# A change to a kernel

A Trainium2 kernel in Tile. Each change is traced through the code before it is run; then its result is given, and at the end why.

## The inputs

From the reference program:

~~~python
D_MODEL = 1024
BATCH = 1
SEQ = 512
DEPTH = 2
N_A_LAYERS = DEPTH // 2
N_B_LAYERS = DEPTH - N_A_LAYERS
CONV_WIDTH = 31
HEAD_DIM = 64
N_HEADS = D_MODEL // HEAD_DIM
N_KV_HEADS = N_HEADS // 4
GROUP = N_HEADS // N_KV_HEADS
WINDOW = 128
BLOCK = 128
N_BUCKETS = 32
MAX_DISTANCE = 128
D_FF = -(-8 * D_MODEL // (3 * 256)) * 256
EPS = 1e-6
NEG_INF = -1e30
kernel_name = "yoco_conformer_swa_sink_hybrid"
_drawn_inputs = setup_inputs
def setup_inputs(seed: int = 0) -> dict:
    key = jax.random.key(seed)
    ks = jax.random.split(key, 24)
    f32 = jnp.float32
    D, HD, KVD = D_MODEL, N_HEADS * HEAD_DIM, N_KV_HEADS * HEAD_DIM
    nrm = lambda k, shape, scale: jax.random.normal(k, shape, f32) * scale
    gain = lambda k, shape: 1.0 + 0.05 * jax.random.normal(k, shape, f32)
    return {
        "x": jax.random.normal(ks[0], (BATCH, SEQ, D), f32),
        "norm_mix": gain(ks[1], (DEPTH, D)),
        "norm_ffn": gain(ks[2], (DEPTH, D)),
        "conv_w_pw1": nrm(ks[3], (N_A_LAYERS, D, 2 * D), D ** -0.5),
        "conv_b_pw1": nrm(ks[4], (N_A_LAYERS, 2 * D), 0.02),
        "conv_w_dw": nrm(ks[5], (N_A_LAYERS, CONV_WIDTH, D), CONV_WIDTH ** -0.5),
        "conv_b_dw": nrm(ks[6], (N_A_LAYERS, D), 0.02),
        "conv_ln_g": gain(ks[7], (N_A_LAYERS, D)),
        "conv_ln_b": nrm(ks[8], (N_A_LAYERS, D), 0.02),
        "conv_w_pw2": nrm(ks[9], (N_A_LAYERS, D, D), D ** -0.5),
        "conv_b_pw2": nrm(ks[10], (N_A_LAYERS, D), 0.02),
        "norm_kv": gain(ks[11], (D,)),
        "w_kv": nrm(ks[12], (D, 2 * KVD), D ** -0.5),
        "w_q": nrm(ks[13], (N_B_LAYERS, D, HD), D ** -0.5),
        "w_o": nrm(ks[14], (N_B_LAYERS, HD, D), HD ** -0.5),
        "sinks": nrm(ks[15], (N_B_LAYERS, N_HEADS), 0.5),
        "rel_bias": nrm(ks[16], (N_BUCKETS, N_HEADS), 0.5),
        "ffn_w_up": nrm(ks[17], (DEPTH, D, 2 * D_FF), D ** -0.5),
        "ffn_w_down": nrm(ks[18], (DEPTH, D_FF, D), D_FF ** -0.5),
        "norm_final": gain(ks[19], (D,)),
    }
def setup_inputs(seed=0):
    import zlib
    import numpy as np
    out = dict(_drawn_inputs(seed))
    spreads = {}
    factors = {'conv_b_pw1': 3.659, 'conv_ln_b': 4.162, 'norm_kv': 4.739, 'sinks': 8.0}
    for name, (base, spread) in spreads.items():
        noise = np.random.default_rng([zlib.crc32(name.encode()), seed]).standard_normal(out[name].shape)
        drawn = base * np.exp(spread * noise) if base else spread * noise
        out[name] = __import__('jax').numpy.asarray(drawn.astype(out[name].dtype))
    for name, factor in factors.items():
        out[name] = (out[name] * factor).astype(out[name].dtype)
    return out
~~~

## The kernel

This version passes the check below.

~~~python
from contextlib import ExitStack
import numpy as np
import concourse.bass as bass
import concourse.tile as tile
from concourse import mybir
from concourse.masks import make_identity
from concourse._compat import with_exitstack
F32 = mybir.dt.float32
F32R = mybir.dt.float32r
AF = mybir.ActivationFunctionType
ALU = mybir.AluOpType
PSUM = bass.MemoryType.PSUM
DRAM = bass.MemoryType.DRAM
P = 128
D = 1024
S = 512
FF = 2816
KT = D // P
FT = FF // P
TAPS = 31
PAD = TAPS - 1
NH = 16
HD = 64
NBLK = S // P
BAND = 2 * P
NBUCKET = 32
EPS = 1e-6
NEG = -1e30
HALVES0 = ((0, 8), (8, 11))
HALVES1 = ((0, 6), (6, 11))
CONV0 = ((0, 14, 17),) * 6 + ((0, 12, 19), (16, 0, 15))
FULL = {("pw1", ct) for ct in range(KT)}
CONV1 = ((0, 18, 13),) * 8
RATE = 2.3
DIAGS = 1
Q_HEADS = [g * 8 + s * 4 + j for g in range(2) for j in range(4) for s in range(2)]
HEAD_COLS = np.concatenate([np.arange(h * HD, (h + 1) * HD) for h in Q_HEADS])
PARAM_COLS = {}
_c = 0
for _n, _k in (("mix0", 8), ("mix1", 8), ("ffn0", 8), ("ffn1", 8), ("b1", 16), ("bdw", 8),
               ("lng", 8), ("lnb", 8), ("b2", 8), ("kv", 8), ("fin", 8)):
    PARAM_COLS[_n] = _c
    _c += _k
NPARAM = _c
def chunk_plan():
    plan = []
    def pw2():
        for g in range(2):
            for kp in range(KT // 2):
                plan.append(("pw2", kp, g))
    def ffn(layer, lo, hi):
        for pair in range(lo, hi):
            for half in range(2):
                for which in range(2):
                    plan.append(("up", layer, pair, half, which))
        for g in range(2):
            for kp in range(lo, hi):
                plan.append(("down", layer, kp, g))
    for ct in range(KT):
        plan.append(("pw1", ct))
        plan.append(("pw1", KT + ct))
    for _ in range(2):
        pw2()
        ffn(0, *HALVES0[0])
    ffn(0, *HALVES0[1])
    for part in range(2):
        for half in range(2):
            plan.append(("kv", part, half))
    for g in range(2):
        for kp in range(KT // 2):
            plan.append(("q", kp, g))
    for part in range(2):
        for g in range(2):
            for kp in range(2):
                plan.append(("o", part * 2 + kp, g))
    ffn(1, *HALVES1[0])
    ffn(1, *HALVES1[1])
    return plan
PLAN = chunk_plan()
CHUNKS = list(dict.fromkeys(PLAN))
CHUNK_AT = {c: i for i, c in enumerate(CHUNKS)}
def lay_weights(w):
    out = np.empty((len(CHUNKS), P, 1024), np.float32)
    q = w["w_q"][0][:, HEAD_COLS]
    o = w["w_o"][0][HEAD_COLS, :]
    for i, c in enumerate(CHUNKS):
        if c[0] == "pw1":
            t = w["conv_w_pw1"][0][:, c[1] * P:(c[1] + 1) * P].reshape(KT, P, P)
        elif c[0] in ("kv", "up"):
            if c[0] == "kv":
                src, half, col = w["w_kv"], c[2], c[1] * 256
            else:
                src, half, col = w["ffn_w_up"][c[1]], c[3], c[4] * FF + c[2] * 256
            t = src[half * 512:(half + 1) * 512, col:col + 256].reshape(4, P, 256)
        else:
            src = {"pw2": w["conv_w_pw2"][0], "q": q, "o": o}.get(c[0])
            if src is None:
                src = w["ffn_w_down"][c[1]]
            kp, g = c[-2], c[-1]
            t = src[kp * 256:(kp + 1) * 256, g * 512:(g + 1) * 512].reshape(2, P, 512)
        out[i].reshape(P, t.shape[0], t.shape[2])[...] = t.transpose(1, 0, 2)
    return out
def lay_params(w):
    vecs = {
        "mix0": w["norm_mix"][0], "mix1": w["norm_mix"][1],
        "ffn0": w["norm_ffn"][0], "ffn1": w["norm_ffn"][1],
        "b1": w["conv_b_pw1"][0], "bdw": w["conv_b_dw"][0],
        "lng": w["conv_ln_g"][0], "lnb": w["conv_ln_b"][0],
        "b2": w["conv_b_pw2"][0], "kv": w["norm_kv"], "fin": w["norm_final"],
    }
    return np.concatenate([vecs[n].reshape(-1, P) for n in PARAM_COLS]).T.copy()
def band_onehot():
    dist = np.arange(128)
    half = NBUCKET // 2
    ratio = np.log(np.maximum(dist, 1).astype(np.float32) / half) / np.float32(np.log(128 / half))
    large = np.minimum(half + (ratio * (NBUCKET - half)).astype(np.int32), NBUCKET - 1)
    bucket = np.where(dist < half, dist, large)
    t = np.zeros((NBUCKET + 1, 3 * P), np.float32)
    t[NBUCKET, :] = 1.0
    for j in range(128, 256):
        t[NBUCKET, j] = 0.0
        t[bucket[255 - j], j] = 1.0
    return t
@with_exitstack
def hybrid_trunk(ctx: ExitStack, tc: tile.TileContext, xT, W, prm_in, wdw_in, sinks, relb, onehot, outT):
    nc = tc.nc
    cpool = ctx.enter_context(tc.tile_pool(name="const", bufs=1))
    quads = ctx.enter_context(tc.tile_pool(name="quads", bufs=11))
    wpool = ctx.enter_context(tc.tile_pool(name="wts", bufs=3))
    tmp = ctx.enter_context(tc.tile_pool(name="tmp", bufs=5))
    small = ctx.enter_context(tc.tile_pool(name="small", bufs=4))
    ps = ctx.enter_context(tc.tile_pool(name="ps", bufs=8, space=PSUM))
    dpool = ctx.enter_context(tc.tile_pool(name="dram", bufs=1, space=DRAM))
    ctr = [0]
    def uid(s):
        ctr[0] += 1
        return f"{s}{ctr[0]}"
    def bank():
        return ps.tile([P, 512], F32, tag="bank", name=uid("bank"))
    def quad(dt=F32R):
        return quads.tile([P, 4, 512], dt, tag="quad", name=uid("quad"))
    def temp():
        return tmp.tile([P, 512], F32, tag="tmp", name=uid("tmp"))
    def f32(ap):
        return ap.bitcast(F32)
    stream = {"dma": 0, "split": 0, "use": 0}
    raws, splits = {}, {}
    DMA_AHEAD, SPLIT_AHEAD = 6, 2
    lo_engine = [nc.vector]
    def load(upto):
        while stream["dma"] < min(len(PLAN), upto):
            i = stream["dma"]
            r = wpool.tile([P, 1024], F32, tag="raw", name=uid("raw"), bufs=4)
            nc.sync.dma_start(r, W[CHUNK_AT[PLAN[i]]])
            raws[i] = r
            stream["dma"] += 1
    def advance():
        u = stream["use"]
        load(u + DMA_AHEAD)
        while stream["split"] < min(len(PLAN), u + SPLIT_AHEAD):
            i = stream["split"]
            r = raws.pop(i)
            stream["split"] += 1
            if PLAN[i] in FULL:
                splits[i] = (r, None)
                continue
            hi = wpool.tile([P, 1024], F32R, tag="whi", name=uid("whi"))
            lo = wpool.tile([P, 1024], F32R, tag="wlo", name=uid("wlo"))
            nc.scalar.copy(hi, r)
            lo_engine[0].tensor_sub(lo, r, f32(hi))
            splits[i] = (hi, lo)
    background = []
    rate = [0]
    def tick(n):
        while n > 0 and background:
            if next(background[0], "end") == "end":
                background.pop(0)
            else:
                n -= 1
    def flush():
        tick(1 << 30)
    due = [0.0]
    def get(*key):
        advance()
        due[0] += rate[0]
        tick(int(due[0]))
        due[0] -= int(due[0])
        i = stream["use"]
        assert PLAN[i] == key, (PLAN[i], key)
        stream["use"] += 1
        hi, lo = splits.pop(i)
        n = {"pw1": 8, "kv": 4, "up": 4}.get(key[0], 2)
        sh = dict(a=n)
        return tuple(w and w.rearrange("p (a b) -> p a b", **sh) for w in (hi, lo))
    def mm3(out, w, x, start, stop):
        nc.tensor.matmul(out, w[0], x[0], start=start, stop=False)
        nc.tensor.matmul(out, w[0], x[1], start=False, stop=False)
        nc.tensor.matmul(out, w[1], x[0], start=False, stop=stop)
    class Act:
        def __init__(self, n, w=512):
            self.per = 2048 // w
            self.q = [tuple(quads.tile([P, self.per, w], F32R, tag="quad", name=uid("quad")) for _ in range(2))
                      for _ in range(-(-n // self.per))]
        def __getitem__(self, i):
            a, b = self.q[i // self.per]
            return a[:, i % self.per, :], b[:, i % self.per, :]
    h = [cpool.tile([P, 512], F32, tag=f"h{i}", name=f"h{i}") for i in range(KT)]
    prm = cpool.tile([P, NPARAM], F32, tag="prm", name="prm")
    nc.sync.dma_start(prm, prm_in)
    nc.sync.dma_start(h[0], xT[0])
    load(1)
    for i in range(1, KT):
        nc.sync.dma_start(h[i], xT[i])
        if i == 3:
            load(2)
    wdw = cpool.tile([P, KT, TAPS], F32, tag="wdw", name="wdw")
    nc.sync.dma_start(wdw, wdw_in)
    ident = cpool.tile([P, P], F32, tag="ident", name="ident")
    make_identity(nc, ident)
    ones_c = cpool.tile([P, 1], F32, tag="ones_c", name="ones_c")
    nc.gpsimd.memset(ones_c, 1.0)
    ones_m = cpool.tile([P, P], F32, tag="ones_m", name="ones_m")
    nc.gpsimd.memset(ones_m, 1.0)
    mean_m = cpool.tile([P, P], F32, tag="mean_m", name="mean_m")
    nc.gpsimd.memset(mean_m, 1.0 / D)
    mhalf = cpool.tile([P, 4], F32, tag="mhalf", name="mhalf")
    nc.gpsimd.memset(mhalf, -0.5)
    def col(name, i):
        c = PARAM_COLS[name] + i
        return prm[:, c:c + 1]
    warm = small.tile([P, 4], F32, tag="warm", name="warm")
    nc.scalar.copy(warm, mhalf)
    ALL = slice(0, S)
    HALF = (slice(0, 256), slice(256, 512))
    class Rms:
        def __init__(self, bc, tok=ALL, eng=None):
            self.acc = None
            self.bc, self.tok, self.w = bc, tok, tok.stop - tok.start
            self.eng = eng or nc.gpsimd
            self.stage = 0
        def add(self, t):
            sq = temp()[:, 0:self.w]
            nc.scalar.square(sq, t)
            if self.acc is None:
                self.acc = sq
            else:
                self.eng.tensor_add(sq, self.acc, sq)
                self.acc = sq
        def step1(self):
            if self.stage:
                return
            self.stage = 1
            n = self.w // P
            st = bank()
            for i in range(n):
                nc.tensor.matmul(st[:, i:i + 1], self.acc[:, i * P:(i + 1) * P], ones_c, start=True, stop=True)
            ms = small.tile([P, 4], F32, tag="ms", name=uid("ms"))
            nc.vector.tensor_scalar(ms[:, 0:n], st[:, 0:n], 1.0 / D, EPS, op0=ALU.mult, op1=ALU.add)
            self.rs = small.tile([P, 4], F32, tag="rs", name=uid("rs"))
            nc.gpsimd.tensor_tensor(self.rs[:, 0:n], ms[:, 0:n], mhalf[:, 0:n], op=ALU.pow)
            self.diag = temp()[:, 0:self.w]
            nc.vector.tensor_mul(self.diag.rearrange("p (n q) -> p n q", n=n),
                                 ident.unsqueeze(1).to_broadcast([P, n, P]),
                                 self.rs[:, 0:n].unsqueeze(2).to_broadcast([P, n, P]))
        def step2(self):
            self.step1()
            if self.stage == 2:
                return self.bc[:, self.tok]
            self.stage = 2
            pb = bank()[:, 0:self.w]
            nc.tensor.matmul(pb, ones_m, self.diag, start=True, stop=True)
            nc.scalar.copy(self.bc[:, self.tok], pb)
            return self.bc[:, self.tok]
    def new_bc():
        return tmp.tile([P, 512], F32, tag="rsbc", name=uid("rsbc"), bufs=2)
    def split_scaled(dst, src, g):
        nc.scalar.mul(dst[0], src, g)
        nc.vector.scalar_tensor_tensor(dst[1], src, g, f32(dst[0]), op0=ALU.mult, op1=ALU.subtract)
    def split(dst, src):
        nc.scalar.copy(dst[0], src)
        nc.vector.tensor_sub(dst[1], src, f32(dst[0]))
    def cut(pair, tok):
        return pair[0][:, tok], pair[1][:, tok]
    def down_group(keys, act_of, banks, on_step=None):
        nk = len(keys)
        for ci, (key, kts) in enumerate(keys):
            whi, wlo = get(*key)
            order = [(k, m) for k in range(2) for m in range(4)]
            if ci == nk - 1:
                order = [(k, m) for m in range(4) for k in range(2)]
            for k, m in order:
                sl = slice(m * P, (m + 1) * P)
                mm3(banks[m], (whi[:, k, sl], wlo[:, k, sl]), act_of(kts + k),
                    ci == 0 and k == 0, ci == nk - 1 and k == 1)
                if on_step is not None and ci < nk - 1 and m == 3:
                    on_step()
            if on_step is not None and ci == nk - 1:
                on_step()
                on_step()
    def ffn_part(layer, part, xg, tok, rms, on_h=None):
        lo, hi = (HALVES0, HALVES1)[layer][part]
        w = tok.stop - tok.start
        hid = Act(2 * (hi - lo), w)
        for pair in range(lo, hi):
            banks = [bank()[:, 0:w] for _ in range(4)]
            for half in range(2):
                for which in range(2):
                    whi, wlo = get("up", layer, pair, half, which)
                    order = [(k, m) for k in range(4) for m in range(2)]
                    if half == 1:
                        order = [(k, m) for m in range(2) for k in range(4)]
                    for k, m in order:
                        sl = slice(m * P, (m + 1) * P)
                        mm3(banks[which * 2 + m], (whi[:, k, sl], wlo[:, k, sl]), cut(xg[half * 4 + k], tok),
                            half == 0 and k == 0, half == 1 and k == 3)
                    if half == 0 and which == 1:
                        rms.step1()
            rs_bc = rms.step2()
            for m in range(2):
                t1, t2 = temp()[:, 0:w], temp()[:, 0:w]
                nc.vector.tensor_mul(t1, banks[m], rs_bc)
                nc.scalar.activation(t1, t1, AF.Silu)
                nc.vector.tensor_mul(t2, banks[2 + m], rs_bc)
                nc.gpsimd.tensor_mul(t2, t1, t2)
                split(hid[2 * (pair - lo) + m], t2)
        for g in range(2):
            banks = [bank()[:, 0:w] for _ in range(4)]
            down_group([(("down", layer, kp, g), 2 * (kp - lo)) for kp in range(lo, hi)],
                       lambda kt: hid[kt], banks)
            for m in range(4):
                t = h[g * 4 + m][:, tok]
                nc.vector.tensor_add(t, banks[m], t)
                if on_h is not None:
                    on_h(g * 4 + m)
    class Next:
        def __init__(self, gains, x=None, bc=None, tok=ALL):
            self.gains, self.tok = gains, tok
            self.x, self.rms = x, None
            self.bc = bc
        def on_h(self, i):
            if self.x is None:
                self.x = {self.gains[0]: Act(KT)}
            if self.rms is None:
                self.bc = new_bc() if self.bc is None else self.bc
                self.rms = Rms(self.bc, self.tok)
            g = self.gains[0]
            split_scaled(cut(self.x[g][i], self.tok), h[i][:, self.tok], col(g, i))
            self.rms.add(h[i][:, self.tok])
        def later(self):
            for g in self.gains[1:]:
                self.x[g] = Act(KT)
                for i in range(KT):
                    split_scaled(self.x[g][i], h[i], col(g, i))
                    yield
    r0 = Rms(new_bc())
    xr = Act(KT)
    xg = [q[:, i, :] for q in (quad(F32), quad(F32)) for i in range(4)]
    for i in range(KT):
        nc.vector.tensor_scalar(xg[i], h[i], col("mix0", i), None, op0=ALU.mult)
        split(xr[i], xg[i])
        if i == 0:
            advance()
    for i in range(KT):
        r0.add(h[i])
    with tc.tile_pool(name="conv", bufs=2) as cv:
        a_pad = []
        def pw1(ct):
            pa, pg = bank(), bank()
            def project(out, w, tok):
                for k in range(KT):
                    if w[1] is None:
                        nc.tensor.matmul(out[:, tok], w[0][:, k, :], xg[k][:, tok], start=k == 0, stop=k == KT - 1)
                    else:
                        mm3(out[:, tok], (w[0][:, k, :], w[1][:, k, :]), cut(xr[k], tok), k == 0, k == KT - 1)
            if ct < KT - 1:
                project(pa, get("pw1", ct), ALL)
                project(pg, get("pw1", KT + ct), ALL)
                flush()
                gate(ct, pa, pg, ALL)
            else:
                wa, wg = get("pw1", ct), get("pw1", KT + ct)
                flush()
                for tok in HALF:
                    qa, qg = (pa, pg) if tok.start == 0 else (bank(), bank())
                    project(qa, wa, tok)
                    project(qg, wg, tok)
                    gate(ct, qa, qg, tok)
                    if tok.start == 0:
                        yield
        def gate(ct, pa, pg, tok):
            w = tok.stop - tok.start
            if tok.start == 0:
                a = cv.tile([P, PAD + S], F32, tag=f"apad{ct}", name=uid("apad"), bufs=1)
                nc.gpsimd.memset(a[:, 0:PAD], 0.0)
                a_pad.append(a)
            a = a_pad[ct][:, PAD + tok.start:PAD + tok.stop]
            sig, ta = temp()[:, 0:w], temp()[:, 0:w]
            rs_bc = r0.step2()[:, tok]
            nc.vector.tensor_mul(sig, pg[:, tok], rs_bc)
            nc.vector.tensor_mul(ta, pa[:, tok], rs_bc)
            nc.scalar.activation(sig, sig, AF.Sigmoid, bias=col("b1", KT + ct))
            nc.vector.scalar_tensor_tensor(a, ta, col("b1", ct), sig, op0=ALU.add, op1=ALU.mult)
        dwhi = cv.tile([P, KT * TAPS], F32R, tag="dwhi", name="dwhi", bufs=1)
        dwlo = cv.tile([P, KT * TAPS], F32R, tag="dwlo", name="dwlo", bufs=1)
        neg_mean = cpool.tile([P, P], F32, tag="neg_mean", name="neg_mean")
        nc.gpsimd.memset(neg_mean, -1.0 / P)
        split((dwhi, dwlo), wdw.rearrange("p a b -> p (a b)"))
        last_dg = [quads.tile([P, CONV0[KT - 1][0], P], F32R, tag="quad", name=uid("dgq")) for _ in range(2)]
        def prebuild():
            n = CONV0[KT - 1][0]
            for j in range(0, n, 4):
                w = min(4, n - j)
                i = (KT - 1) * TAPS + j
                for dst, src in zip(last_dg, (dwhi, dwlo)):
                    nc.vector.tensor_mul(dst[:, j:j + w, :], ident.unsqueeze(1).to_broadcast([P, w, P]),
                                         f32(src[:, i:i + w]).unsqueeze(2).to_broadcast([P, w, P]))
        def diag(ct, j):
            if ct == KT - 1:
                return [q[:, j, :] for q in last_dg]
            pair = []
            for nm, src in (("dhi", dwhi), ("dlo", dwlo)):
                t = cv.tile([P, P], F32R, tag=nm, name=uid(nm), bufs=DIAGS)
                i = ct * TAPS + j
                nc.scalar.mul(t, ident, f32(src[:, i:i + 1]))
                pair.append(t)
            return pair
        W2 = 256
        class Conv:
            def __init__(self, ct, hf, n_pe, n_pool, n_dve):
                assert n_pe + n_pool + n_dve == TAPS
                self.a = a_pad[ct][:, hf * W2:(hf + 1) * W2 + PAD]
                self.ct, self.n_pe, self.n_pool = ct, n_pe, n_pool
            def tap(self, j):
                return wdw[:, self.ct, j:j + 1]
            def main(self, shift):
                a, n_pool = self.a, self.n_pool
                taps_d = list(range(self.n_pe + n_pool, TAPS))
                nd = len(taps_d)
                self.c = [cv.tile([P, W2], F32, tag=f"c{e}", name=uid("c")) for e in range(2)]
                self.acc, pi = None, 0
                for i, j in enumerate(taps_d):
                    while pi * nd < n_pool * (i + 1):
                        jp = self.n_pe + pi
                        pr = cv.tile([P, W2], F32, tag="pr", name=uid("pr"), bufs=4)
                        nc.scalar.mul(pr, a[:, jp:jp + W2], self.tap(jp))
                        if self.acc is not None:
                            nc.gpsimd.tensor_add(pr, self.acc, pr)
                        self.acc = pr
                        pi += 1
                    src, ci = a[:, j:j + W2], self.c[i % 2]
                    if i == 0:
                        nc.vector.tensor_scalar(ci, src, self.tap(j), col("bdw", self.ct), op0=ALU.mult, op1=ALU.add)
                    elif i == 1 and shift is None:
                        nc.vector.tensor_scalar(ci, src, self.tap(j), None, op0=ALU.mult)
                    else:
                        nc.vector.scalar_tensor_tensor(ci, src, self.tap(j), shift if i == 1 else ci,
                                                       op0=ALU.mult, op1=ALU.add)
                    if i == 0 and self.n_pe:
                        self.ax = [cv.tile([P, PAD + W2], F32R, tag=f"a{e}", name=uid("ax"), bufs=1) for e in range(2)]
                        split(self.ax, a)
                        self.dg = [diag(self.ct, k) for k in range(self.n_pe)]
                    yield
            def finish(self, yt):
                c, acc = self.c, self.acc
                if self.n_pe:
                    pc = bank()[:, 0:W2]
                    for j in range(self.n_pe):
                        mm3(pc, self.dg[j], cut(self.ax, slice(j, j + W2)), j == 0, j == self.n_pe - 1)
                    nc.vector.tensor_add(c[0], c[0], c[1])
                    if acc is not None:
                        nc.vector.tensor_add(c[0], acc, c[0])
                    nc.vector.tensor_add(yt, pc, c[0])
                else:
                    nc.gpsimd.tensor_add(c[0], c[0], acc)
                    nc.gpsimd.tensor_add(yt, c[0], c[1])
        class Half:
            def __init__(self, hf):
                self.hf = hf
                self.y = quads.tile([P, KT, W2], F32, tag="quad", name=uid("y"))
                self.sum = self.sqsum = self.shift = None
            def accumulate(self, name, acc, t, eng):
                if acc is None:
                    return t
                r = cv.tile([P, W2], F32, tag=name, name=uid(name))
                eng.tensor_add(r, acc, t)
                return r
            def main(self, ct, counts):
                self.cv = Conv(ct, self.hf, *counts)
                yield from self.cv.main(self.shift)
            def finish(self, ct):
                yt = self.y[:, ct, :]
                self.cv.finish(yt)
                if ct == 0:
                    return
                if ct == 1:
                    y0 = self.y[:, 0, :]
                    pm = bank()[:, 0:W2]
                    nc.tensor.matmul(pm, neg_mean, y0, start=True, stop=True)
                    self.shift = cv.tile([P, W2], F32, tag="shift", name=uid("shift"), bufs=1)
                    nc.scalar.copy(self.shift, pm)
                    nc.vector.tensor_add(y0, y0, self.shift)
                    nc.vector.tensor_add(yt, yt, self.shift)
                    self.sum = y0
                    self.sqsum = cv.tile([P, W2], F32, tag="sqsum", name=uid("sqsum"))
                    nc.scalar.square(self.sqsum, y0)
                sq = temp()[:, 0:W2]
                nc.scalar.square(sq, yt)
                last = ct == KT - 1
                self.sum = self.accumulate("ysum", self.sum, yt, nc.vector if last else nc.gpsimd)
                self.sqsum = self.accumulate("sqsum", self.sqsum, sq, nc.vector)
            def norm(self):
                bg = self.hf > 0
                st = bank()
                for n in range(2):
                    for e, src in enumerate((self.sum, self.sqsum)):
                        c = 2 * e + n
                        nc.tensor.matmul(st[:, c:c + 1], src[:, n * P:(n + 1) * P], ones_c, start=True, stop=True)
                mv = small.tile([P, 4], F32, tag="mv", name=uid("mv"))
                nc.vector.tensor_scalar(mv, st[:, 0:4], 1.0 / D, None, op0=ALU.mult)
                m2 = small.tile([P, 2], F32, tag="m2", name=uid("m2"))
                nc.vector.tensor_mul(m2, mv[:, 0:2], mv[:, 0:2])
                var = small.tile([P, 2], F32, tag="var", name=uid("var"))
                nc.vector.scalar_tensor_tensor(var, mv[:, 2:4], EPS, m2, op0=ALU.add, op1=ALU.subtract)
                if bg:
                    yield
                rr = small.tile([P, 4], F32, tag="rr", name=uid("rr"))
                nc.gpsimd.tensor_tensor(rr[:, 0:2], var, mhalf[:, 0:2], op=ALU.pow)
                nc.vector.tensor_mul(rr[:, 2:4], mv[:, 0:2], rr[:, 0:2])
                if bg:
                    yield
                dg = temp()
                nc.vector.tensor_mul(dg.rearrange("p (n q) -> p n q", n=4),
                                     ident.unsqueeze(1).to_broadcast([P, 4, P]),
                                     rr.unsqueeze(2).to_broadcast([P, 4, P]))
                if bg:
                    yield
                pb = bank()
                nc.tensor.matmul(pb, ones_m, dg, start=True, stop=True)
                if bg:
                    yield
                self.z = z = Act(KT, 256)
                for i in range(KT):
                    t = temp()[:, 0:256]
                    nc.vector.tensor_mul(t, self.y[:, i, :], pb[:, 0:256])
                    nc.vector.tensor_sub(t, t, pb[:, 256:512])
                    nc.scalar.activation(t, t, AF.Silu, scale=col("lng", i), bias=col("lnb", i))
                    split(z[i], t)
                    yield
        def pw2(z, nxt):
            for g in range(2):
                banks = [bank()[:, 0:256] for _ in range(4)]
                down_group([(("pw2", kp, g), 2 * kp) for kp in range(KT // 2)], lambda kt: z[kt], banks)
                for m in range(4):
                    i = g * 4 + m
                    t = h[i][:, nxt.tok]
                    nc.vector.scalar_tensor_tensor(t, banks[m], col("b2", i), t, op0=ALU.add, op1=ALU.add)
                    nxt.on_h(i)
        h0 = Half(0)
        rate[0] = 7
        for ct in range(KT):
            if ct > 0:
                background.append(h0.main(ct - 1, CONV0[ct - 1]))
            steps = pw1(ct)
            next(steps, None)
            if ct > 0:
                h0.finish(ct - 1)
            if ct == 1:
                prebuild()
        rate[0] = 0
        nc.scalar.activation(warm, a_pad[KT - 1][:, PAD:PAD + 4], AF.Silu)
        last = h0.main(KT - 1, CONV0[KT - 1])
        next(last)
        next(steps, None)
        for _ in last:
            pass
        h0.finish(KT - 1)
        for _ in h0.norm():
            pass
        h1 = Half(1)
        def second():
            for ct in range(KT):
                yield from h1.main(ct, CONV1[ct])
                h1.finish(ct)
                yield
            yield from h1.norm()
        background.append(second())
        rate[0] = RATE
        x0 = {"ffn0": Act(KT)}
        bc0 = new_bc()
        n0 = Next(("ffn0",), x0, bc0, HALF[0])
        pw2(h0.z, n0)
        ffn_part(0, 0, x0["ffn0"], HALF[0], n0.rms)
        flush()
        n1 = Next(("ffn0",), x0, bc0, HALF[1])
        pw2(h1.z, n1)
        ffn_part(0, 0, x0["ffn0"], HALF[1], n1.rms)
    class Both:
        def step1(self):
            pass
        def step2(self):
            return bc0
    nxt = Next(("kv", "mix1"))
    with tc.tile_pool(name="attn", bufs=2) as at:
        bias = at.tile([P, NH, BAND], F32, tag="bias", name="bias", bufs=1)
        lhs = at.tile([NBUCKET + 1, NH], F32, tag="lhs", name="lhs", bufs=1)
        oh = at.tile([NBUCKET + 1, 3 * P], F32, tag="oh", name="oh", bufs=1)
        sk = at.tile([P, NH], F32, tag="sk", name="sk", bufs=1)
        nc.sync.dma_start(sk, sinks.to_broadcast([P, NH]))
        nc.sync.dma_start(lhs[0:NBUCKET, :], relb)
        nc.sync.dma_start(oh, onehot)
        nc.vector.memset(lhs[NBUCKET:NBUCKET + 1, :], NEG)
        pf = bank()
        nc.tensor.matmul(pf[0:NH, 0:3 * P], lhs, oh, start=True, stop=True)
        fs = at.tile([NH, 3 * P], F32, tag="fs", name="fs", bufs=1)
        nc.vector.tensor_copy(fs, pf[0:NH, 0:3 * P])
        fd = dpool.tile([P, NH, 3 * P], F32, tag="fd", name="fd")
        nc.sync.dma_start(fd.rearrange("q h k -> h q k"), fs.unsqueeze(1).to_broadcast([NH, P, 3 * P]))
        nc.sync.dma_start(bias, bass.AP(tensor=fd.tensor, offset=fd.offset + 127,
                                        ap=[[NH * 3 * P - 1, P], [3 * P, NH], [1, BAND]]))
        ffn_part(0, 1, x0["ffn0"], ALL, Both(), nxt.on_h)
        x, rms = nxt.x, nxt.rms
        background.append(nxt.later())
        rate[0] = 2
        xkv = x["kv"]
        kq = quads.tile([P, 2, 2, 512], F32R, tag="quad", name="kq")
        vq = quads.tile([P, 2, 4, 256], F32R, tag="quad", name="vq")
        kb = [bank() for _ in range(2)]
        for half in range(2):
            whi, wlo = get("kv", 0, half)
            for k in range(4):
                for m in range(2):
                    sl = slice(m * P, (m + 1) * P)
                    mm3(kb[m], (whi[:, k, sl], wlo[:, k, sl]), xkv[half * 4 + k],
                        half == 0 and k == 0, half == 1 and k == 3)
        rms.step1()
        vb = [bank() for _ in range(4)]
        for half in range(2):
            whi, wlo = get("kv", 1, half)
            for k in range(4):
                xh, xl = xkv[half * 4 + k]
                for n in range(4):
                    ts = slice(n * P, (n + 1) * P)
                    mm3(vb[n][:, 0:256], (xh[:, ts], xl[:, ts]), (whi[:, k, :], wlo[:, k, :]),
                        half == 0 and k == 0, half == 1 and k == 3)
            if half == 0:
                rs_bc = rms.step2()
                rs = rms.rs
                for m in range(2):
                    t = temp()
                    nc.vector.tensor_mul(t, kb[m], rs_bc)
                    split((kq[:, 0, m, :], kq[:, 1, m, :]), t)
        flush()
        rate[0] = 0
        for n in range(4):
            t = temp()
            nc.vector.tensor_scalar(t[:, 0:256], vb[n][:, 0:256], rs[:, n:n + 1], None, op0=ALU.mult)
            split((vq[:, 0, n, :], vq[:, 1, n, :]), t[:, 0:256])
        qs = [None, None]
        os_ = [None, None]
        def q_evac(g, banks):
            qs[g] = (quad(), quad())
            for m in range(4):
                t = temp()
                nc.vector.scalar_tensor_tensor(t, banks[m], HD ** -0.5, rs_bc, op0=ALU.mult, op1=ALU.mult)
                split((qs[g][0][:, m, :], qs[g][1][:, m, :]), t)
        def unit(gp, g, n):
            off = HD * g
            rows = slice(off, off + HD)
            qt = slice(n * P, (n + 1) * P)
            k0 = max(n - 1, 0) * P
            nk = 1 if n == 0 else 2
            w = nk * P
            head0 = gp * 8 + g * 4
            sc = at.tile([P, 4, BAND], F32, tag="sc", name=uid("sc"))
            m4 = small.tile([P, 4], F32, tag="m4", name=uid("m4"))
            for hp in range(2):
                pb = bank().rearrange("p (a b) -> p a b", a=2)
                for e in range(2):
                    j = hp * 2 + e
                    qh, ql = qs[gp][0][rows, j, qt], qs[gp][1][rows, j, qt]
                    kh, kl = kq[rows, 0, gp, k0:k0 + BAND], kq[rows, 1, gp, k0:k0 + BAND]
                    mm3(pb[:, e, :], (qh, ql), (kh, kl), True, True)
                for e in range(2):
                    j = hp * 2 + e
                    nc.vector.tensor_tensor_reduce(
                        sc[:, j, 0:w], pb[:, e, 0:w], bias[:, head0 + j, BAND - w:BAND],
                        op0=ALU.add, op1=ALU.max, scale=1.0, scalar=sk[:, head0 + j:head0 + j + 1],
                        accum_out=m4[:, j:j + 1])
            yield
            nm = small.tile([P, 4], F32, tag="nm", name=uid("nm"))
            nc.vector.tensor_scalar(nm, m4, -1.0, None, op0=ALU.mult)
            es = small.tile([P, 4], F32, tag="es", name=uid("es"))
            nc.vector.tensor_sub(es, sk[:, head0:head0 + 4], m4)
            nc.scalar.activation(es, es, AF.Exp)
            sm = small.tile([P, 4], F32, tag="sm", name=uid("sm"))
            for j in range(4):
                nc.scalar.activation(sc[:, j, 0:w], sc[:, j, 0:w], AF.Exp, bias=nm[:, j:j + 1],
                                     accum_out=sm[:, j:j + 1])
            nc.vector.tensor_add(sm, sm, es)
            nc.vector.reciprocal(sm, sm)
            for j in range(4):
                nc.gpsimd.tensor_scalar(sc[:, j, 0:w], sc[:, j, 0:w], sm[:, j:j + 1], 0.0,
                                        op0=ALU.mult, op1=ALU.add)
            yield
            pts = []
            for kb_ in range(nk):
                pt = bank()
                for j in range(4):
                    nc.tensor.transpose(pt[:, j * P:(j + 1) * P], sc[:, j, kb_ * P:(kb_ + 1) * P], ident)
                hi = at.tile([P, 512], F32R, tag="pth", name=uid("pth"), bufs=2)
                lo = at.tile([P, 512], F32R, tag="ptl", name=uid("ptl"), bufs=2)
                nc.scalar.copy(hi, pt)
                nc.vector.tensor_sub(lo, pt, f32(hi))
                pts.append((hi, lo))
            yield
            po = bank()
            for kb_ in range(nk):
                blk = k0 // P + kb_
                vs = slice(gp * P, (gp + 1) * P)
                mm3(po, (vq[:, 0, blk, vs], vq[:, 1, blk, vs]), pts[kb_], kb_ == 0, kb_ == nk - 1)
            src = po[rows, :].rearrange("p (j q) -> p j q", j=4)
            if os_[gp] is None:
                os_[gp] = (quad(), quad())
            nc.scalar.copy(os_[gp][0][rows, :, qt], src)
            nc.vector.tensor_sub(os_[gp][1][rows, :, qt], src, f32(os_[gp][0][rows, :, qt]))
            yield
        def pipeline(gp):
            units = [unit(gp, g, n) for n in range(NBLK) for g in range(2)]
            done = 0
            for t in range(len(units) + 3):
                for d in (3, 2, 1, 0):
                    if 0 <= t - d < len(units):
                        next(units[t - d])
                yield
        def drain(it):
            for _ in it:
                pass
        xq = x["mix1"]
        banks = [bank() for _ in range(4)]
        down_group([(("q", kp, 0), 2 * kp) for kp in range(4)], lambda kt: xq[kt], banks)
        q_evac(0, banks)
        p0 = pipeline(0)
        banks = [bank() for _ in range(4)]
        down_group([(("q", kp, 1), 2 * kp) for kp in range(4)], lambda kt: xq[kt], banks,
                   on_step=lambda: next(p0, None))
        q_evac(1, banks)
        drain(p0)
        p1 = pipeline(1)
        nxt = Next(("ffn1",))
        for part in range(2):
            for g in range(2):
                banks = [bank() for _ in range(4)]
                down_group([(("o", part * 2 + kp, g), 2 * kp) for kp in range(2)],
                           lambda kt: (os_[part][0][:, kt, :], os_[part][1][:, kt, :]), banks,
                           on_step=(lambda: next(p1, None)) if part == 0 else None)
                for m in range(4):
                    i = g * 4 + m
                    nc.vector.tensor_add(h[i], banks[m], h[i])
                    if part == 1:
                        nxt.on_h(i)
            if part == 0:
                drain(p1)
    ffn_part(1, 0, nxt.x["ffn1"], ALL, nxt.rms)
    fin = Rms(new_bc())
    ffn_part(1, 1, nxt.x["ffn1"], ALL, nxt.rms, lambda i: fin.add(h[i]))
    rs_bc = fin.step2()
    for i in range(KT):
        t = temp()
        if i % 3 == 2:
            nc.scalar.mul(t, h[i], col("fin", i))
            nc.gpsimd.tensor_mul(t, t, rs_bc)
        else:
            nc.vector.scalar_tensor_tensor(t, h[i], col("fin", i), rs_bc, op0=ALU.mult, op1=ALU.mult)
        nc.sync.dma_start(outT[i], t)
def kernel(**inputs):
    import concourse.bacc as bacc
    from concourse.bass_utils import run_bass_kernel_spmd
    w = {k: np.asarray(v) for k, v in inputs.items()}
    arrays = {
        "in_xT_dram": np.ascontiguousarray(w["x"][0].T).reshape(KT, P, S),
        "in_W_dram": lay_weights(w),
        "in_prm_dram": lay_params(w),
        "in_wdw_dram": np.ascontiguousarray(
            w["conv_w_dw"][0].reshape(TAPS, KT, P).transpose(2, 1, 0)),
        "in_sinks_dram": np.ascontiguousarray(w["sinks"]),
        "in_relb_dram": np.ascontiguousarray(w["rel_bias"]),
        "in_onehot_dram": band_onehot(),
    }
    nc = bacc.Bacc("TRN2", target_bir_lowering=False, num_devices=1)
    args = [nc.dram_tensor(n, a.shape, mybir.dt.from_np(a.dtype), kind="ExternalInput").ap()
            for n, a in arrays.items()]
    args.append(nc.dram_tensor("out_0_dram", (KT, P, S), F32, kind="ExternalOutput").ap())
    with tile.TileContext(nc, schedule_with_timeline_sim=True) as tc:
        hybrid_trunk(tc, *args)
    r = run_bass_kernel_spmd(nc, [arrays], core_ids=[0])
    got = r.results[0]["out_0_dram"].reshape(D, S)
    return np.ascontiguousarray(got.T).reshape(1, S, D)
~~~

## The check

Each version is built for the chip and then run in the instruction-level simulator with its race detector on. The run must end, and the outputs must be finite and agree with the reference within bounds. A version can fail by a data race, a semaphore race, a deadlock, NaN or inf, wrong values, a read of memory that it has not written, or a refusal by the build. The simulator fills memory that was never written with NaN and refuses most reads of bytes that still belong to an earlier tile. Tile gives a tile its slot at its first write; tiles of one tag take their slots in the order in which the code first writes them, while other ready work may be reordered; a deadlock over slots is found when the kernel is built.

## Change 1, to the kernel above

~~~diff
--- before.py
+++ after.py
@@ -1,4 +1,4 @@
-from contextlib import ExitStack
+from contextlib import ExitStack, nullcontext
 import numpy as np
 import concourse.bass as bass
 import concourse.tile as tile
@@ -432,13 +432,17 @@
                 self.ct, self.n_pe, self.n_pool = ct, n_pe, n_pool
             def tap(self, j):
                 return wdw[:, self.ct, j:j + 1]
-            def main(self, shift):
+            def main(self, shift, after):
                 a, n_pool = self.a, self.n_pool
                 taps_d = list(range(self.n_pe + n_pool, TAPS))
                 nd = len(taps_d)
                 self.c = [cv.tile([P, W2], F32, tag=f"c{e}", name=uid("c")) for e in range(2)]
                 self.acc, pi = None, 0
                 for i, j in enumerate(taps_d):
+                    if after is not None and i < 2:
+                        ctx2 = tc.issue_after(after)
+                    else:
+                        ctx2 = nullcontext()
                     while pi * nd < n_pool * (i + 1):
                         jp = self.n_pe + pi
                         pr = cv.tile([P, W2], F32, tag="pr", name=uid("pr"), bufs=4)
@@ -448,13 +452,15 @@
                         self.acc = pr
                         pi += 1
                     src, ci = a[:, j:j + W2], self.c[i % 2]
-                    if i == 0:
-                        nc.vector.tensor_scalar(ci, src, self.tap(j), col("bdw", self.ct), op0=ALU.mult, op1=ALU.add)
-                    elif i == 1 and shift is None:
-                        nc.vector.tensor_scalar(ci, src, self.tap(j), None, op0=ALU.mult)
-                    else:
-                        nc.vector.scalar_tensor_tensor(ci, src, self.tap(j), shift if i == 1 else ci,
-                                                       op0=ALU.mult, op1=ALU.add)
+                    with ctx2:
+                        if i == 0:
+                            nc.vector.tensor_scalar(ci, src, self.tap(j), col("bdw", self.ct),
+                                                    op0=ALU.mult, op1=ALU.add)
+                        elif i == 1 and shift is None:
+                            nc.vector.tensor_scalar(ci, src, self.tap(j), None, op0=ALU.mult)
+                        else:
+                            nc.vector.scalar_tensor_tensor(ci, src, self.tap(j), shift if i == 1 else ci,
+                                                           op0=ALU.mult, op1=ALU.add)
                     if i == 0 and self.n_pe:
                         self.ax = [cv.tile([P, PAD + W2], F32R, tag=f"a{e}", name=uid("ax"), bufs=1) for e in range(2)]
                         split(self.ax, a)
@@ -474,8 +480,8 @@
                     nc.gpsimd.tensor_add(c[0], c[0], acc)
                     nc.gpsimd.tensor_add(yt, c[0], c[1])
         class Half:
-            def __init__(self, hf):
-                self.hf = hf
+            def __init__(self, hf, after=None):
+                self.hf, self.after = hf, after
                 self.y = quads.tile([P, KT, W2], F32, tag="quad", name=uid("y"))
                 self.sum = self.sqsum = self.shift = None
             def accumulate(self, name, acc, t, eng):
@@ -486,7 +492,7 @@
                 return r
             def main(self, ct, counts):
                 self.cv = Conv(ct, self.hf, *counts)
-                yield from self.cv.main(self.shift)
+                yield from self.cv.main(self.shift, self.after)
             def finish(self, ct):
                 yt = self.y[:, ct, :]
                 self.cv.finish(yt)
@@ -542,7 +548,9 @@
                 for i in range(KT):
                     t = temp()[:, 0:256]
                     nc.vector.tensor_mul(t, self.y[:, i, :], pb[:, 0:256])
-                    nc.vector.tensor_sub(t, t, pb[:, 256:512])
+                    sub = nc.vector.tensor_sub(t, t, pb[:, 256:512])
+                    if i == 3:
+                        self.gate_ins = sub
                     nc.scalar.activation(t, t, AF.Silu, scale=col("lng", i), bias=col("lnb", i))
                     split(z[i], t)
                     yield
@@ -567,7 +575,7 @@
             if ct == 1:
                 prebuild()
         rate[0] = 0
-        nc.scalar.activation(warm, a_pad[KT - 1][:, PAD:PAD + 4], AF.Silu)
+        nc.scalar.activation(warm, a_pad[KT - 1][:, PAD + S - 4:], AF.Silu)
         last = h0.main(KT - 1, CONV0[KT - 1])
         next(last)
         next(steps, None)
@@ -576,7 +584,7 @@
         h0.finish(KT - 1)
         for _ in h0.norm():
             pass
-        h1 = Half(1)
+        h1 = Half(1, h0.gate_ins.ins)
         def second():
             for ct in range(KT):
                 yield from h1.main(ct, CONV1[ct])
~~~

### Trace

1. The hunks in order.
 - Import: adds `nullcontext`.
 - `Conv.main`: takes `after`. For `i < 2` it builds `ctx2 = tc.issue_after(after)`, otherwise `nullcontext()`.
 - The three-way vector op on `ci` (tags `c0`, `c1`) is wrapped in `with ctx2:`. Its operands are unchanged.
 - `Half.__init__` and `Half.main`: store `after` and pass it on.
 - `norm`: keeps the handle of the `tensor_sub` at `i == 3` as `self.gate_ins`.
 - Warm activation: the read moves from `a_pad[KT - 1][:, PAD:PAD + 4]` to `a_pad[KT - 1][:, PAD + S - 4:]`.
 - `h1 = Half(1, h0.gate_ins.ins)`.
 - No pool, tag, PSUM bank or shape of a tile changes.

2. The `ctx2` lines. `after` is None for h0, so `h0 = Half(0)` gives `nullcontext()` on each of its trips, and a single `nullcontext` is entered once per trip. For h1 a fresh `tc.issue_after(after)` object is built on trips `i = 0` and `i = 1` and is entered once by `with ctx2:`. On trip 2, and on the last trip, 12 (`CONV1` has 13 DVE taps, `i` 0 to 12), it is `nullcontext()`. The `yield` lies outside the `with`, so no context stays open across a generator switch. That closes the question of foreign instructions being caught in the block.

3. The wrapped operands. For h1 at ct=0, `i == 0` runs `tensor_scalar(ci, src, tap, col("bdw",0))`, and `i == 1` with `shift` None runs the multiply only. From ct=2 on, `i == 1` uses `self.shift`, written in `finish(1)` of the same half. All of these match the old text, run on VectorE, and read and write SBUF, so legality is unchanged.

4. The handle. Could `h0.gate_ins` be missing when `Half(1, h0.gate_ins.ins)` runs? The line `for _ in h0.norm(): pass` exhausts the generator. Its loop over `range(KT)` passes i=0, i=3 (where it is set) and i=7. The assignment therefore precedes its use. For h1's own `norm`, `gate_ins` is also set but never read. Whether the returned object has `.ins` is not printed, and no fault is charged to it.

5. A cycle through the new edges? Each edge goes from h1's two first-tap ops to the `tensor_sub` of h0's norm at i=3. That subtract is traced earlier, reads `pb` and a `temp()` tile, and needs h0's sums. It reads nothing that h1 writes. Slots: `c0` and `c1` have two buffers each (pool `conv`, `bufs=2`). h0's last pair was consumed in `h0.finish(KT - 1)`, traced before the norm, so slot releases do not wait on h1. The `tmp` tiles of norm are first written in code order, before h1's. `pr` tiles of h1 lie outside the `with`; `nc.scalar.mul(pr, ...)` and the Pool add may run ahead, with four slots. They are consumed by Pool adds in their own chain, which ends without needing the first tap. No back edge forms, and a NoSync edge on one in-order engine only orders issue. No deadlock follows from these lines.

6. The data of the gate. The edge carries no data, so nothing is newly read or overwritten. RAW and WAR tracking on `c` and `a_pad` is untouched.

7. The warm read. Old: columns 30 to 33 of `a_pad[7]`. New: `PAD + S - 4:` on a tile `[P, PAD + S]` = [128, 542], that is columns 538 to 541. The output `warm` is `[P, 4]`, so shapes agree and the slice is within bounds. Who writes columns 538 to 541 before this read? Writers of `a_pad[7]` are all in `gate`: the memset of columns 0 to 29, then `scalar_tensor_tensor(a, ...)` with `a = a_pad[ct][:, PAD + tok.start:PAD + tok.stop]`.

8. The hand run of `pw1`. For ct=0 to 6, `gate(ct, pa, pg, ALL)` writes columns 30 to 541 in one op. For ct=7 the other branch runs: `for tok in HALF`, first tok 0..256, so `gate` writes columns 30 to 285, then `if tok.start == 0: yield`. The outer loop calls `next(steps, None)` once for ct=7 and stops at that yield. The loop then goes on with `h0.finish(6)`, leaves, sets `rate[0] = 0`, and runs the warm activation. Only afterwards, following `last = h0.main(...)` and `next(last)`, does the second `next(steps, None)` resume the generator with tok 256..512, which writes columns 286 to 541.

9. Could the flow reach the second half earlier? `steps` is not in `background`; `flush()` and `tick` drive only `h0.main`. `next(steps, None)` appears once inside the loop and once after the warm line. So at the warm line columns 286 to 541 are unwritten in program order. Dependencies are traced in that order: the warm activation gets no RAW edge to the later `gate`, and that later `gate` is instead held behind the read as a WAR. Scheduling therefore cannot repair it.

10. What lies in those bytes? Tag `apad7` has `bufs=1` and is allocated once in the `conv` pool, which is opened for the first time over space of its own while the earlier pools stay open. The tile takes its slot at its first write, the memset of columns 0 to 29. Nothing wrote columns 538 to 541, so the simulator's NaN fill is still there. The old read at columns 30 to 33 was covered by the first half's `gate`; the moved read is not covered. ScalarE takes all 128 partitions of it as an operand of Silu.

11. Does the result matter? `warm` is read by nobody, so no output is poisoned and wrong values in an output are not expected. The fault lies at the read itself, which the check names as a failure: a read of memory that it has not written. NaN on the way would be the same event.

12. Weighing. The issue-order edges, the handle and the tile slots show no fault. The moved warm read touches columns 538 to 541 of `a_pad[7]` before the only instruction that writes them, on every schedule, and is met in the middle of the kernel. The forecast is a failure by a read of never-written memory, with a NaN report as the less likely label.

Verdict before the run: it reads memory that it has not written, or goes out of bounds (chance of passing: 5 in 100).

### Result

The version read memory that it had not written, or went out of bounds.

~~~text
RuntimeError: Attempt to read data for sbuf tensor apad228_1070 (id: 233) accessed memory that's uninitialized
~~~

## Trying a fix

Steps 7 to 10 found it: the tensor in `apad228_1070` is likely `a_pad[7]`, whose columns 538 to 541 `warm` reads before the second `next(steps, None)` writes them. The read must follow that call, which keeps the new columns. Nothing printed gives 1070 or id 233.

~~~diff
--- before.py
+++ after.py
@@ -576,8 +576,8 @@
                 prebuild()
         rate[0] = 0
-        nc.scalar.activation(warm, a_pad[KT - 1][:, PAD + S - 4:], AF.Silu)
         last = h0.main(KT - 1, CONV0[KT - 1])
         next(last)
         next(steps, None)
+        nc.scalar.activation(warm, a_pad[KT - 1][:, PAD + S - 4:], AF.Silu)
         for _ in last:
             pass
~~~

The resumed generator calls `gate` for columns 286 to 541, so the moved activation depends on a traced writer of all four columns. No tile, slot or bank is added, and nobody reads `warm`. The build already accepted `issue_after`. What remains is a second fault hidden behind the first, since the run stopped before h1, or a slot conflict from the changed schedule; both look unlikely. Chance of passing: 93 in 100.

The patched version passed the check.

The pass confirms that the warm read, traced after the second `next(steps, None)`, meets written bytes; the patched version was not run on a chip. The patch cures the fault and adds only the order that the read needs. It gives up an activation traced ahead of the last half's projections, and keeps columns 538 to 541 and every `issue_after` edge. The try named `a_pad[7]` only as likely; the pass bears the name out, since the patch moves only the read of that tile.

## Why change 1 failed

Tile derives dependencies from the order in which the code traces accesses: a read gets no data edge to a write traced after it, and a later write of the same columns is held behind the read. The two runs bear this out, since moving this one read ended the error. Before the change `PAD:PAD + 4` lay within the columns that the first half's `gate` had written.

On a chip (not run), the activation would take leftover bytes into `warm`, which no printed line reads later; outputs would not change. Only the checker objects.

The trace in hindsight. Steps 7 to 9 decided it: the column range, the single `next(steps, None)` before the warm line, and the later writer. They hold.

Step 10 rests partly on a guess: "opened for the first time over space of its own" is not shown by a printed address, though the message does report uninitialized bytes. Step 4 left `.ins` open, and the simulator's message settles that the build accepted the handle. The patched version keeps the `issue_after` edges and passes, which bears out step 5's finding of no deadlock.

Step 5 is wrong in one detail: the last `pr` sum of h1 is not consumed inside its own chain but by `nc.gpsimd.tensor_add(c[0], c[0], acc)` in `finish`, which does need the first tap. The edge on that tap leads only to the earlier `tensor_sub`, so no cycle follows.

To carry over. When a read of a tile moves to other columns, find the instruction that writes those columns and check that it is traced before the read. Where a generator writes them, count the `next` calls on that generator that are traced before the read.
